# A change to a kernel

A Trainium2 kernel in Tile for eight cores. Each change is traced through the code before it is run; then its result is given, and at the end why.

## The inputs

From the reference program:

~~~python
D_MODEL = 1024
BATCH = 1
SEQ = 256
DEPTH = 1
CHUNK = 64
Q_BLOCK = 128
EPS = 1e-6
D_ATTN = D_MODEL // 2
HEAD_DIM = 64
N_HEADS = D_ATTN // HEAD_DIM
N_IDX_HEADS = 4
IDX_DIM = 64
TOPK_MAX = 256
D_POOL = D_MODEL // 2
POOL_WINDOWS = (2, 4, 8, 16)
N_POOL_GROUPS = len(POOL_WINDOWS)
POOL_GROUP_DIM = D_POOL // N_POOL_GROUPS
N_BRANCH = 2
N_EXPERTS = 32
TOP_K_EXPERTS = 4
D_EXPERT = D_MODEL
SWIGLU_LIMIT = 7.0
SWIGLU_ALPHA = 1.702
_WIDTHS = (D_ATTN, D_ATTN, D_ATTN, N_IDX_HEADS * IDX_DIM, IDX_DIM, N_IDX_HEADS, D_POOL, N_BRANCH * D_MODEL)
D_IN_PROJ = sum(_WIDTHS)
SPLIT_OFFSETS = tuple(int(v) for v in np.cumsum(_WIDTHS)[:-1])
kernel_name = "hybrid_dsa_pool_moe_block"
_drawn_inputs = setup_float32
def setup_float32(seed: int = 0) -> dict:
    key = jax.random.key(0)
    ks = jax.random.split(key, 20)
    f32 = jnp.float32
    nrm = lambda k, shape, s: jax.random.normal(k, shape, f32) * s
    return {
        "x": nrm(ks[0], (BATCH, SEQ, D_MODEL), 1.0),
        "attn_norm_g": 1.0 + nrm(ks[1], (DEPTH, D_MODEL), 0.05),
        "w_in": nrm(ks[2], (DEPTH, D_MODEL, D_IN_PROJ), D_MODEL ** -0.5),
        "q_norm_g": 1.0 + nrm(ks[3], (DEPTH, HEAD_DIM), 0.05),
        "k_norm_g": 1.0 + nrm(ks[4], (DEPTH, HEAD_DIM), 0.05),
        "pool_w": nrm(ks[5], (DEPTH, N_POOL_GROUPS, POOL_GROUP_DIM, POOL_GROUP_DIM), POOL_GROUP_DIM ** -0.5),
        "pool_b": nrm(ks[6], (DEPTH, D_POOL), 0.02),
        "pool_scale": 1.0 + nrm(ks[7], (DEPTH, D_POOL), 0.05),
        "w_branch_attn": nrm(ks[8], (DEPTH, D_ATTN, D_MODEL), D_ATTN ** -0.5),
        "w_branch_pool": nrm(ks[9], (DEPTH, D_POOL, D_MODEL), D_POOL ** -0.5),
        "w_out": nrm(ks[10], (DEPTH, D_MODEL, D_MODEL), D_MODEL ** -0.5),
        "ffn_norm_g": 1.0 + nrm(ks[11], (DEPTH, D_MODEL), 0.05),
        "router_w": nrm(ks[12], (DEPTH, D_MODEL, N_EXPERTS), D_MODEL ** -0.5),
        "router_b": nrm(ks[13], (DEPTH, N_EXPERTS), 0.01),
        "expert_w1": nrm(ks[14], (DEPTH, N_EXPERTS, D_MODEL, 2 * D_EXPERT), D_MODEL ** -0.5),
        "expert_b1": nrm(ks[15], (DEPTH, N_EXPERTS, 2 * D_EXPERT), 0.02),
        "expert_w2": nrm(ks[16], (DEPTH, N_EXPERTS, D_EXPERT, D_MODEL), D_EXPERT ** -0.5),
        "expert_b2": nrm(ks[17], (DEPTH, N_EXPERTS, D_MODEL), 0.02),
    }
def setup_float32(seed=0):
    import zlib
    import numpy as np
    out = dict(_drawn_inputs(seed))
    spreads = {}
    factors = {'q_norm_g': 4.13, 'k_norm_g': 3.072, 'expert_b1': 5.503, 'expert_b2': 6.362}
    for name, (base, spread) in spreads.items():
        noise = np.random.default_rng([zlib.crc32(name.encode()), seed]).standard_normal(out[name].shape)
        drawn = base * np.exp(spread * noise) if base else spread * noise
        out[name] = __import__('jax').numpy.asarray(drawn.astype(out[name].dtype))
    for name, factor in factors.items():
        out[name] = (out[name] * factor).astype(out[name].dtype)
    return out
def setup_inputs():
    return {k: jnp.asarray(v).astype(jnp.bfloat16) for k, v in setup_float32(0).items()}
~~~

## The kernel

This version passes the check below.

~~~python
import ml_dtypes
import numpy as np
import concourse.bass as bass
from concourse import mybir
from concourse.kernels.custom_comms.mesh import (
    tile_mesh_allgather_device,
    tile_mesh_alltoall_device,
)
F32 = mybir.dt.float32
BF = mybir.dt.bfloat16
F16 = mybir.dt.float16
ACT = mybir.ActivationFunctionType
ALU = mybir.AluOpType
AX = mybir.AxisListType
GROUPS = [list(range(8))]
EIGHT = ("core_a", "core_b", "hbm")
S = 256
D = 1024
CAP = 64
NEG = -1.0e30
ZAP = -3.0e38
RING = 25
AHEAD = 5
def input_shard_spec():
    return {
        "pool_w": (None, ("core_a", "core_b"), None, "hbm"),
        "pool_b": (None, EIGHT),
        "pool_scale": (None, EIGHT),
        "w_branch_attn": (None, None, EIGHT),
        "w_branch_pool": (None, None, EIGHT),
        "w_out": (None, None, ("core_a", "core_b")),
        "ffn_norm_g": (None, ("core_a", "core_b")),
        "router_w": (None, ("core_a", "core_b"), None),
        "expert_w1": (None, EIGHT, None, None),
        "expert_b1": (None, EIGHT, None),
        "expert_w2": (None, EIGHT, None, None),
        "expert_b2": (None, EIGHT, None),
    }
def _tables():
    t = np.arange(S)
    pool = np.zeros((4, S, S), np.float32)
    for g, w in enumerate((2, 4, 8, 16)):
        lo = np.maximum(t + 1 - w, 0)
        cnt = (t + 1 - lo).astype(np.float32)
        s = t[:, None]
        inside = (s >= lo[None]) & (s <= t[None])
        pool[g] = np.where(inside, 1.0 / cnt[None], 0.0) - np.eye(S, dtype=np.float32)
    adm = np.zeros((8, S), np.float32)
    for c in range(8):
        adm[c, (c // 2 + 1) * 64:] = NEG
    consts = np.zeros((128, 128 + 128 + 64), np.float32)
    consts[:, 0:128] = np.eye(128)
    consts[:, 128:256] = np.triu(np.ones((128, 128)), 1)
    consts[:, 256:320] = np.arange(64)[None]
    hot = np.zeros((5, 2, 4, CAP), np.float32)
    for e in range(4):
        hot[e, 0, e] = 1.0
        hot[e, 1, e] = 2.0
    hot[4, 0] = 1.0
    one = np.concatenate([np.zeros((1, D)), np.ones((1, D))], 1)
    b16 = ml_dtypes.bfloat16
    return pool.astype(np.float16), adm, consts.astype(b16), hot.reshape(5, -1).astype(b16), one.astype(b16)
def kernel(tc, ins, outs):
    nc = tc.nc
    pool_np, adm_np, consts_np, hot_np, one_np = _tables()
    pool_tab = nc.inline_tensor(pool_np, name="pool_tab")
    adm_tab = nc.inline_tensor(adm_np, name="adm_tab")
    const_tab = nc.inline_tensor(consts_np, name="const_tab")
    hot_tab = nc.inline_tensor(hot_np, name="hot_tab")
    one_tab = nc.inline_tensor(one_np, name="one_tab")
    sp_pid = nc.sync.partition_id()
    act_pid = nc.scalar.partition_id()
    dve_pid = nc.vector.partition_id()
    pe_pid = nc.tensor.partition_id()
    with (
        tc.tile_pool(name="ring", bufs=RING) as ring,
        tc.tile_pool(name="big", bufs=8) as bigp,
        tc.tile_pool(name="sb", bufs=1) as sb,
        tc.tile_pool(name="tmp", bufs=1) as tmp,
        tc.tile_pool(name="ps", bufs=7, space=bass.MemoryType.PSUM) as psp,
        tc.tile_pool(name="psw", bufs=1, space=bass.MemoryType.PSUM) as pswp,
        tc.manual_schedule(
            engines={mybir.EngineType.PE, mybir.EngineType.Activation, mybir.EngineType.DVE}
        ),
    ):
        def bank(name):
            return psp.tile([128, 512], F32, name=name, tag="bank")
        def big(shape, dt, name):
            return bigp.tile(shape, dt, name=name, tag="big")
        onesb = sb.tile([128, 384], BF, name="onesb")
        nc.vector.memset(onesb[:], 1.0)
        warm = sb.tile([1, 2], F32, name="warm")
        nc.vector.memset(warm[:], 0.0)
        nc.scalar.activation(warm[:, 1:2], warm[:, 0:1], ACT.Exp)
        pwarm = pswp.tile([128, 512], F32, name="pwarm")
        def keep_warm(n, cols=256):
            for _ in range(n):
                nc.tensor.matmul(
                    pwarm[:, 0:cols], onesb[:, 0:128], onesb[:, 0:cols], start=True, stop=True, skip_group_check=True
                )
        keep_warm(26, 128)
        xs = big([128, 2, D], BF, "xs")
        consts = sb.tile([128, 320], BF, name="consts")
        g1 = sb.tile([128, 8], BF, name="g1")
        nc.sync.dma_start(out=consts[:, 0:128], in_=const_tab[:, 0:128])
        nc.sync.dma_start(out=xs[:, 0, :], in_=ins["x"][0, 0:128, :])
        nc.sync.dma_start(out=xs[:, 1, :], in_=ins["x"][0, 128:256, :])
        nc.sync.dma_start(out=g1[:], in_=ins["attn_norm_g"][0].rearrange("(p k) -> p k", k=8))
        win = ins["w_in"][0].rearrange("(p k) c -> p k c", k=8)
        widx = sb.tile([128, 8, 324], BF, name="widx")
        nc.sync.dma_start(out=widx[:], in_=win[:, :, 1536:1860])
        adm = sb.tile([32, S], F32, name="adm")
        nc.sync.dma_start(out=adm[:], in_=adm_tab[bass.ds(sp_pid, 1), :].to_broadcast([32, S]))
        wqkvu = sb.tile([128, 8, 320], BF, name="wqkvu")
        nc.sync.dma_start(out=wqkvu[:, :, 0:64], in_=win[:, :, bass.ds(sp_pid * 64, 64)])
        nc.sync.dma_start(out=wqkvu[:, :, 64:128], in_=win[:, :, bass.ds(sp_pid * 64 + 512, 64)])
        nc.sync.dma_start(out=wqkvu[:, :, 128:192], in_=win[:, :, bass.ds(sp_pid * 64 + 1024, 64)])
        nc.sync.dma_start(out=wqkvu[:, :, 192:320], in_=win[:, :, bass.ds((sp_pid // 2) * 128 + 1860, 128)])
        ptab = sb.tile([128, 2, S], F16, name="ptab")
        nc.sync.dma_start(
            out=ptab[:],
            in_=pool_tab[bass.ds(sp_pid // 2, 1), :, :].rearrange("o (a p) t -> p (o a) t", p=128),
        )
        small = sb.tile([64, 4], BF, name="small")
        poolw = sb.tile([128, 64], BF, name="poolw")
        nc.sync.dma_start(out=poolw[:], in_=ins["pool_w"][0, 0])
        nc.sync.dma_start(out=consts[:, 128:320], in_=const_tab[:, 128:320])
        nc.gpsimd.dma_start(out=small[:, 0:1], in_=ins["q_norm_g"][0].unsqueeze(1))
        nc.gpsimd.dma_start(out=small[:, 1:2], in_=ins["k_norm_g"][0].unsqueeze(1))
        nc.gpsimd.dma_start(out=small[:, 2:3], in_=ins["pool_b"][0].unsqueeze(1))
        nc.gpsimd.dma_start(out=small[:, 3:4], in_=ins["pool_scale"][0].unsqueeze(1))
        wg = sb.tile([128, 8, 2, 128], BF, name="wg")
        nc.sync.dma_start(out=wg[:, :, 0, :], in_=win[:, :, bass.ds(sp_pid * 128 + 2372, 128)])
        nc.sync.dma_start(out=wg[:, :, 1, :], in_=win[:, :, bass.ds(sp_pid * 128 + 3396, 128)])
        wba = sb.tile([64, 8, 128], BF, name="wba")
        wbp = sb.tile([64, 8, 128], BF, name="wbp")
        nc.sync.dma_start(out=wba[:], in_=ins["w_branch_attn"][0].rearrange("(r p) c -> p r c", p=64))
        nc.sync.dma_start(out=wbp[:], in_=ins["w_branch_pool"][0].rearrange("(r p) c -> p r c", p=64))
        wo = sb.tile([128, 8, 256], BF, name="wo")
        nc.sync.dma_start(out=wo[:], in_=ins["w_out"][0].rearrange("(k p) c -> p k c", p=128))
        xown = sb.tile([128, 256], BF, name="xown")
        sp_half = sp_pid % 2
        nc.sync.dma_start(
            out=xown[:],
            in_=ins["x"][0, bass.ds(sp_half * 128, 128), bass.ds((sp_pid // 2) * 256, 256)],
        )
        rw = sb.tile([128, 2, 32], BF, name="rw")
        nc.gpsimd.dma_start(out=rw[:], in_=ins["router_w"][0].rearrange("(j p) e -> p j e", p=128))
        g2c = sb.tile([128, 2], BF, name="g2c")
        nc.gpsimd.dma_start(out=g2c[:], in_=ins["ffn_norm_g"][0].rearrange("(j p) -> p j", p=128))
        g2r = sb.tile([128, 256], BF, name="g2r")
        nc.gpsimd.dma_start(out=g2r[:], in_=ins["ffn_norm_g"][:, :].to_broadcast([128, 256]))
        rbr = sb.tile([128, 32], BF, name="rbr")
        nc.gpsimd.dma_start(out=rbr[:], in_=ins["router_b"][:, :].to_broadcast([128, 32]))
        b1 = sb.tile([5, 2 * D], BF, name="b1")
        b2 = sb.tile([4, D], BF, name="b2")
        hot = sb.tile([5, 2, 4, CAP], BF, name="hot")
        nc.gpsimd.dma_start(out=b1[0:4, :], in_=ins["expert_b1"][0])
        nc.gpsimd.dma_start(out=b1[4:5, :], in_=one_tab[:, :])
        nc.gpsimd.dma_start(out=b2[0:4, :], in_=ins["expert_b2"][0])
        nc.gpsimd.dma_start(out=hot[:].rearrange("p t e c -> p (t e c)"), in_=hot_tab[:, :])
        w1 = ins["expert_w1"]
        w2 = ins["expert_w2"]
        stages = [("w1", 0), ("w1", 1), ("w1", 2), ("w2", 0), ("w1", 3), ("w2", 1)]
        stream = [(kind, i, k) for kind, i in stages for k in range(8)]
        chunks = {}
        issued = []
        def load_chunk(key):
            kind, e, k = key
            if kind == "w1":
                t = ring.tile([128, 2, D], BF, name="chunk", tag="chunk")
                for j in range(2):
                    track(nc.sync.dma_start(
                        out=t[:, j, :], in_=w1[0, e, k * 128:(k + 1) * 128, j * D:(j + 1) * D]
                    ))
            else:
                t = ring.tile([128, 2, 4, 256], BF, name="chunk", tag="chunk")
                q, h = k // 2, k % 2
                for j in range(2):
                    track(nc.sync.dma_start(
                        out=t[:, j],
                        in_=w2[0, 2 * e + j, h * 512:(h + 1) * 512, q * 256:(q + 1) * 256].rearrange(
                            "(k p) c -> p k c", p=128
                        ),
                    ))
            chunks[key] = t
        def track(i):
            if len(issued) >= AHEAD:
                tc.add_manual_dep(
                    i.ins,
                    issued[-AHEAD].ins.name,
                    mybir.DependencyInfo(mybir.DependencyClass.Sync, mybir.DependencyReason.DATA),
                    reason="keep few weight loads in flight",
                )
            issued.append(i)
        for key in stream[:RING]:
            load_chunk(key)
        identb = consts[:, 0:128]
        tri = consts[:, 128:256]
        iota = consts[:, 256:320]
        identf = sb.tile([128, 128], F32, name="identf")
        ident16 = sb.tile([128, 128], F16, name="ident16")
        onesf = sb.tile([128, 128], F32, name="onesf")
        mhalf = sb.tile([128, 4], F32, name="mhalf")
        nc.gpsimd.memset(mhalf[:], -0.5)
        nc.gpsimd.memset(onesf[:], 1.0)
        g1f = sb.tile([128, 8], F32, name="g1f")
        nc.scalar.copy(g1f[:], g1[:])
        nc.vector.tensor_copy(identf[:], identb)
        hi = big([128, 8, S], BF, "hi")
        lo = big([128, 8, S], BF, "lo")
        ss = sb.tile([128, 2], F32, name="ss")
        junk = tmp.tile([128, D], BF, name="junk", tag="gm")
        pts = []
        for j in range(4):
            pts.append(psp.tile([128, 2, S], BF, name="xT", tag="bank"))
        for a in range(2):
            for k in range(8):
                nc.tensor.transpose(
                    pts[k // 2][:, k % 2, a * 128:(a + 1) * 128],
                    xs[:, a, :].rearrange("p (c k) -> p k c", k=8)[:, k, :],
                    identb,
                )
        for a in range(2):
            nc.vector.scalar_tensor_tensor(
                junk[:], xs[:, a, :], 1.0, xs[:, a, :], op0=ALU.mult, op1=ALU.mult, accum_out=ss[:, a:a + 1]
            )
        msq = sb.tile([128, 2], F32, name="msq")
        rs = sb.tile([128, 2], F32, name="rs")
        nc.vector.tensor_scalar(msq[:], ss[:], 1.0 / D, 1e-6, op0=ALU.mult, op1=ALU.add)
        nc.gpsimd.tensor_tensor(rs[:], msq[:], mhalf[:, 0:2], op=ALU.pow)
        for k in range(8):
            nc.scalar.activation(hi[:, k, :], pts[k // 2][:, k % 2, :], ACT.Copy, scale=g1f[:, k:k + 1])
        own = sb.tile([128, 2, 8, 32], BF, name="own")
        nc.scalar.copy(own[:, 0], hi[:, :, bass.ds(act_pid * 32, 32)])
        diag = sb.tile([128, 2, 128], F32, name="diag")
        for k in range(8):
            nc.vector.scalar_tensor_tensor(
                lo[:, k, :], pts[k // 2][:, k % 2, :], g1f[:, k:k + 1], hi[:, k, :], op0=ALU.mult, op1=ALU.subtract
            )
        nc.vector.tensor_copy(own[:, 1], lo[:, :, bass.ds(dve_pid * 32, 32)])
        for a in range(2):
            nc.vector.tensor_scalar(diag[:, a, :], identf[:], rs[:, a:a + 1], None, op0=ALU.mult)
        pik = bank("pik")
        n = 0
        for k in range(8):
            for hl in (hi, lo):
                for c in range(2):
                    nc.tensor.matmul(
                        pik[c * 64:(c + 1) * 64, 0:S], widx[:, k, 256:320], hl[:, k, :], start=n == 0, stop=n == 15,
                        skip_group_check=True,
                    )
                n += 1
            keep_warm(1, 128)
        piq = bank("piq")
        for t in range(2):
            n = 0
            for j in range(2):
                for k in range(8):
                    nc.tensor.matmul(
                        piq[:, t * 32:(t + 1) * 32], widx[:, k, t * 128:(t + 1) * 128], own[:, j, k, :],
                        start=n == 0, stop=n == 15,
                    )
                    n += 1
        piw = bank("piw")
        n = 0
        for j in range(2):
            for k in range(8):
                nc.tensor.matmul(
                    piw[0:32, 0:4], own[:, j, k, :], widx[:, k, 320:324], start=n == 0, stop=n == 15
                )
                n += 1
        ik = sb.tile([128, S], F32, name="ik")
        nc.scalar.copy(ik[:], pik[:, 0:S])
        iq = sb.tile([128, 2, 32], F32, name="iq")
        nc.vector.tensor_copy(iq[:].rearrange("p a c -> p (a c)"), piq[:, 0:64])
        iw = sb.tile([32, 4], F32, name="iw")
        nc.vector.tensor_copy(iw[:], piw[0:32, 0:4])
        pb = bank("rsb")
        nc.tensor.matmul(pb[:, 0:S], onesf[:], diag[:].rearrange("p a c -> p (a c)"), start=True, stop=True)
        rsb = sb.tile([128, S], F32, name="rsb_s")
        relu = big([32, 4, S], F32, "relu")
        pd = [bank("pd0"), bank("pd1")]
        for t in range(2):
            for r in range(2):
                nc.tensor.matmul(
                    pd[r][0:32, t * S:(t + 1) * S], iq[r * 64:(r + 1) * 64, t, :], ik[r * 64:(r + 1) * 64, :],
                    start=True, stop=True,
                )
                nc.scalar.activation(relu[:, 2 * t + r, :], pd[r][0:32, t * S:(t + 1) * S], ACT.Relu)
        nc.scalar.copy(rsb[:], pb[:, 0:S])
        score = sb.tile([32, S], F32, name="score")
        nc.vector.tensor_scalar(score[:], relu[:, 0, :], iw[:, 0:1], None, op0=ALU.mult)
        for h in range(1, 4):
            nc.vector.scalar_tensor_tensor(
                score[:], relu[:, h, :], iw[:, h:h + 1], score[:], op0=ALU.mult, op1=ALU.add
            )
        nc.vector.tensor_tensor(score[:], score[:], rsb[0:32, :], op=ALU.mult)
        nc.vector.tensor_tensor(score[:], score[:], adm[:], op=ALU.add)
        top8 = sb.tile([32, 8, 8], F32, name="top8")
        for r in range(8):
            nc.vector.max(top8[:, r, :], score[:])
            nc.vector.match_replace(score[:], top8[:, r, :], score[:], ZAP)
        mask = sb.tile([32, S], BF, name="mask")
        nc.vector.tensor_scalar(mask[:], score[:], ZAP, NEG, op0=ALU.not_equal, op1=ALU.mult)
        maskg = big([32, 8, S], BF, "maskg")
        tile_mesh_allgather_device(
            tc, maskg[:], mask[:], "R p f -> S p R f", replica_groups=GROUPS, stream="mask"
        )
        nc.gpsimd.tensor_copy(ident16[:], identb)
        smallf = sb.tile([64, 4], F32, name="smallf")
        nc.gpsimd.tensor_copy(smallf[:], small[:])
        gqk = sb.tile([64, 1], F32, name="gqk")
        nc.gpsimd.tensor_tensor(gqk[:], smallf[:, 0:1], smallf[:, 1:2], op=ALU.mult)
        pbs = sb.tile([64, 1], F32, name="pbs")
        nc.gpsimd.tensor_tensor(pbs[:], smallf[:, 2:3], smallf[:, 3:4], op=ALU.mult)
        g2f = sb.tile([128, 2], F32, name="g2f")
        nc.gpsimd.tensor_copy(g2f[:], g2c[:])
        rwg = sb.tile([128, 2, 32], F32, name="rwg")
        for j in range(2):
            nc.gpsimd.tensor_scalar(rwg[:, j, :], rw[:, j, :], g2f[:, j:j + 1], 1.0, op0=ALU.mult, op1=ALU.mult)
        qk = sb.tile([128, 2, 2, 64], F32, name="qk")
        v = sb.tile([128, 2, 64], F16, name="v")
        u = sb.tile([128, 2, 128], F16, name="u")
        qs = sb.tile([128, 4], F32, name="qs")
        junk4 = tmp.tile([128, 64], F32, name="junk4")
        pps = [bank("pqkvu0"), bank("pqkvu1")]
        for a in range(2):
            pp = pps[a]
            n = 0
            for k in range(8):
                for hl in (hi, lo):
                    nc.tensor.matmul(
                        pp[:, 0:320], hl[:, k, a * 128:(a + 1) * 128], wqkvu[:, k, :], start=n == 0, stop=n == 15
                    )
                    n += 1
            nc.scalar.mul(u[:, a, :], pp[:, 192:320], rs[:, a:a + 1])
            nc.scalar.mul(qk[:, a].rearrange("p a c -> p (a c)"), pp[:, 0:128], rs[:, a:a + 1])
            for b in range(2):
                nc.scalar.activation(
                    junk4[:], qk[:, a, b, :], ACT.Square, accum_out=qs[:, 2 * a + b:2 * a + b + 1]
                )
            nc.scalar.mul(v[:, a, :], pp[:, 128:192], rs[:, a:a + 1])
        qm = sb.tile([128, 4], F32, name="qm")
        nc.gpsimd.tensor_scalar(qm[:], qs[:], 1.0 / 64, 1e-6, op0=ALU.mult, op1=ALU.add)
        qr = sb.tile([128, 4], F32, name="qr")
        nc.gpsimd.tensor_tensor(qr[:], qm[:], mhalf[:], op=ALU.pow)
        gt = sb.tile([128, 2, S], F32, name="gt")
        pgs = [bank("pg0"), bank("pg1")]
        def gate(b, ks):
            for k in ks:
                for j, hl in enumerate((hi, lo)):
                    nc.tensor.matmul(
                        pgs[b][:, 0:S], wg[:, k, b, :], hl[:, k, :], start=k == 0 and j == 0, stop=k == 7 and j == 1,
                        skip_group_check=True,
                    )
        gate(0, range(0, 4))
        ppl = bank("ppl")
        for a in range(2):
            nc.tensor.matmul(ppl[:, 0:S], u[:, a, :], ptab[:, a, :], start=a == 0, stop=a == 1)
        yp = sb.tile([128, S], F16, name="yp")
        nc.scalar.copy(yp[:], ppl[:, 0:S])
        gate(0, range(4, 8))
        ppw = bank("ppw")
        nc.tensor.matmul(ppw[0:64, 0:S], poolw[:], yp[:], start=True, stop=True)
        gate(1, range(0, 4))
        pqT = bank("pqT")
        for a in range(2):
            for b in range(2):
                nc.scalar.mul(qk[:, a, b, :], qk[:, a, b, :], qr[:, 2 * a + b:2 * a + b + 1])
                nc.tensor.transpose(
                    pqT[0:64, b * S + a * 128:b * S + (a + 1) * 128], qk[:, a, b, :], identf[:]
                )
        qkT = sb.tile([64, 2, S], F32, name="qkT")
        nc.scalar.mul(qkT[:, 0, :], pqT[0:64, 0:S], gqk[:])
        nc.scalar.copy(qkT[:, 1, :], pqT[0:64, S:2 * S])
        gate(1, range(4, 8))
        ypo = sb.tile([64, S], F16, name="ypo")
        nc.vector.tensor_scalar(ypo[:], ppw[0:64, 0:S], smallf[:, 3:4], pbs[:], op0=ALU.mult, op1=ALU.add)
        ypg = big([64, 8, S], F16, "ypg")
        tile_mesh_allgather_device(
            tc, ypg[:], ypo[:], "R p f -> S p R f", replica_groups=GROUPS, stream="pool"
        )
        for b in range(2):
            nc.vector.tensor_tensor(gt[:, b, :], pgs[b][:, 0:S], rsb[:], op=ALU.mult)
        pxo = psp.tile([128, 2, 128], BF, name="pxo", tag="bank")
        for j in range(2):
            nc.tensor.transpose(pxo[:, j, :], xown[:, j * 128:(j + 1) * 128], identb)
        xoT = sb.tile([128, 2, 128], F32, name="xoT")
        nc.scalar.copy(xoT[:], pxo[:])
        pls = [bank("pl0"), bank("pl1")]
        for a in range(2):
            nc.tensor.matmul(
                pls[a][:, 0:S], qkT[:, 0, a * 128:(a + 1) * 128], qkT[:, 1, :], start=True, stop=False,
                skip_group_check=True,
            )
        keep_warm(14)
        for a in range(2):
            for b in range(4):
                nc.tensor.matmul(
                    pls[a][b * 32:(b + 1) * 32, 0:S], identb[0:32, 0:32], maskg[:, a * 4 + b, :], start=False,
                    stop=b == 3, skip_group_check=True,
                )
        ppt = [
            psp.tile([128, 2, 128], F16, name="ppt0", tag="bank"),
            psp.tile([128, 2, 128], F16, name="ppt1", tag="bank"),
        ]
        mx = sb.tile([128, 2], F32, name="mx")
        nmx = sb.tile([128, 2], F32, name="nmx")
        pe = sb.tile([128, 2, S], F32, name="pe")
        sm = sb.tile([128, 2], F32, name="sm")
        rc = sb.tile([128, 2], F32, name="rc")
        pn = sb.tile([128, 2, S], F16, name="pn")
        pT = sb.tile([128, 2, S], F16, name="pT")
        for a in range(2):
            nc.vector.reduce_max(mx[:, a:a + 1], pls[a][:, 0:S], axis=AX.X)
            nc.vector.tensor_scalar(nmx[:, a:a + 1], mx[:, a:a + 1], -0.125, None, op0=ALU.mult)
            nc.scalar.activation(
                pe[:, a], pls[a][:, 0:S], ACT.Exp, bias=nmx[:, a:a + 1], scale=0.125, accum_out=sm[:, a:a + 1]
            )
        for a in range(2):
            nc.vector.reciprocal(rc[:, a:a + 1], sm[:, a:a + 1])
            nc.vector.tensor_scalar(pn[:, a], pe[:, a], rc[:, a:a + 1], None, op0=ALU.mult)
            for kb in range(2):
                nc.tensor.transpose(ppt[a][:, kb, :], pn[:, a, kb * 128:(kb + 1) * 128], ident16[:])
            dst = pT[:, :, a * 128:(a + 1) * 128]
            if a == 0:
                nc.scalar.copy(dst, ppt[a][:])
            else:
                nc.vector.tensor_copy(dst, ppt[a][:])
            if a == 0:
                keep_warm(2)
        nc.scalar.activation(gt[:].rearrange("p a c -> p (a c)"), gt[:].rearrange("p a c -> p (a c)"), ACT.Tanh, scale=0.5)
        py = bank("py")
        for kb in range(2):
            nc.tensor.matmul(py[0:64, 0:S], v[:, kb, :], pT[:, kb, :], start=kb == 0, stop=kb == 1)
        ya = sb.tile([64, S], F16, name="ya")
        nc.scalar.copy(ya[:], py[0:64, 0:S])
        yag = big([64, 8, S], F16, "yag")
        tile_mesh_allgather_device(
            tc, yag[:], ya[:], "R p f -> S p R f", replica_groups=GROUPS, stream="attn"
        )
        pbp = bank("pbp")
        for r in range(8):
            nc.tensor.matmul(pbp[:, 0:S], wbp[:, r, :], ypg[:, r, :], start=r == 0, stop=r == 7)
        keep_warm(16)
        m2 = sb.tile([128, S], F32, name="m2")
        nc.vector.scalar_tensor_tensor(m2[:], gt[:, 1, :], 1.0, pbp[:, 0:S], op0=ALU.add, op1=ALU.mult)
        pba = bank("pba")
        for r in range(8):
            nc.tensor.matmul(pba[:, 0:S], wba[:, r, :], yag[:, r, :], start=r == 0, stop=r == 7)
        m1 = sb.tile([128, S], F32, name="m1")
        nc.vector.scalar_tensor_tensor(m1[:], gt[:, 0, :], 1.0, pba[:, 0:S], op0=ALU.add, op1=ALU.mult)
        mg = sb.tile([128, S], F16, name="mg")
        nc.vector.tensor_tensor(mg[:], m1[:], m2[:], op=ALU.add)
        mgg = big([128, 8, S], F16, "mgg")
        tile_mesh_allgather_device(
            tc, mgg[:], mg[:], "R p f -> S p R f", replica_groups=GROUPS, stream="merge"
        )
        keep_warm(36)
        pe_half = pe_pid % 2
        pxT = bank("pxT")
        for j in range(2):
            for r in range(8):
                nc.tensor.matmul(
                    pxT[:, j * 128:(j + 1) * 128], wo[:, r, j * 128:(j + 1) * 128],
                    mgg[:, r, bass.ds(pe_half * 128, 128)], start=r == 0, stop=r == 7,
                )
        x2T = sb.tile([128, 2, 128], F32, name="x2T")
        nc.vector.scalar_tensor_tensor(
            x2T[:].rearrange("p a c -> p (a c)"), pxT[:, 0:S], 0.5, xoT[:].rearrange("p a c -> p (a c)"),
            op0=ALU.mult, op1=ALU.add,
        )
        keep_warm(3)
        sqT = sb.tile([128, 2, 128], F32, name="sqT")
        nc.scalar.activation(sqT[:].rearrange("p a c -> p (a c)"), x2T[:].rearrange("p a c -> p (a c)"), ACT.Square)
        prl = bank("prl")
        for j in range(2):
            nc.tensor.matmul(prl[:, 0:32], x2T[:, j, :], rwg[:, j, :], start=j == 0, stop=j == 1)
        for j in range(2):
            nc.tensor.matmul(prl[:, 32:33], sqT[:, j, :], onesf[:, 0:1], start=j == 0, stop=j == 1)
        part = sb.tile([128, 33], F32, name="part")
        nc.vector.tensor_copy(part[:], prl[:, 0:33])
        partg = sb.tile([128, 8, 33], F32, name="partg")
        tile_mesh_allgather_device(
            tc, partg[:], part[:], "R p f -> S p R f", replica_groups=GROUPS, stream="route"
        )
        px = bank("px")
        for r in range(8):
            nc.tensor.matmul(
                px[:, 0:S], mgg[:, r, bass.ds(pe_half * 128, 128)], wo[:, r, :], start=r == 0, stop=r == 7
            )
        x2 = sb.tile([128, 256], F32, name="x2")
        nc.vector.scalar_tensor_tensor(x2[:], px[:, 0:S], 0.5, xown[:], op0=ALU.mult, op1=ALU.add)
        x2s = sb.tile([128, 256], BF, name="x2s")
        nc.vector.tensor_tensor(x2s[:], x2[:], g2r[:], op=ALU.mult)
        x2g = big([128, 8, S], BF, "x2g")
        tile_mesh_allgather_device(
            tc, x2g[:], x2s[:], "R p f -> S p R f", replica_groups=GROUPS, stream="x2"
        )
        keep_warm(20)
        lv = sb.tile([128, 2, 33], F32, name="lv")
        nc.vector.tensor_reduce(lv[:], partg[:].rearrange("p (q a) f -> p a f q", a=2), axis=AX.X, op=ALU.add)
        ms2 = sb.tile([128, 2], F32, name="ms2")
        nc.vector.tensor_scalar(ms2[:], lv[:, :, 32], 1.0 / D, 1e-6, op0=ALU.mult, op1=ALU.add)
        rs2 = sb.tile([128, 2], F32, name="rs2")
        nc.gpsimd.tensor_tensor(rs2[:], ms2[:], mhalf[:, 0:2], op=ALU.pow)
        lg = sb.tile([128, 2, 32], F32, name="lg")
        v8 = sb.tile([128, 2, 8], F32, name="v8")
        nv = sb.tile([128, 2], F32, name="nv")
        ex = sb.tile([128, 2, 32], F32, name="ex")
        sel = sb.tile([128, 2, 32], F32, name="sel")
        den = sb.tile([128, 2], F32, name="den")
        for a in range(2):
            nc.vector.scalar_tensor_tensor(
                lg[:, a, :], lv[:, a, 0:32], rs2[:, a:a + 1], rbr[:], op0=ALU.mult, op1=ALU.add
            )
            nc.vector.max(v8[:, a, :], lg[:, a, :])
            nc.vector.tensor_scalar(sel[:, a, :], lg[:, a, :], v8[:, a, 3:4], None, op0=ALU.is_ge)
        selown = sb.tile([128, 2, 4], BF, name="selown")
        nc.vector.tensor_copy(selown[:], sel[:, :, bass.ds(dve_pid * 4, 4)])
        ppos = bank("ppos")
        nc.tensor.matmul(ppos[:, 0:4], tri, selown[:, 0, :], start=True, stop=True)
        nc.tensor.matmul(ppos[:, 4:8], onesb[:, 0:128], selown[:, 0, :], start=True, stop=False)
        nc.tensor.matmul(ppos[:, 4:8], tri, selown[:, 1, :], start=False, stop=True)
        pos = sb.tile([128, 8], F32, name="pos")
        nc.vector.scalar_tensor_tensor(
            pos[:], selown[:].rearrange("p a c -> p (a c)"), -1000.0, ppos[:, 0:8], op0=ALU.mult, op1=ALU.add
        )
        nc.vector.tensor_scalar(pos[:], pos[:], 1000.0, None, op0=ALU.add)
        nc.vector.tensor_scalar(nv[:], v8[:, :, 0], -1.0, None, op0=ALU.mult)
        keep_warm(6)
        P = sb.tile([128, 2, 4, CAP], F16, name="P")
        for a in range(2):
            for e in range(4):
                nc.vector.tensor_scalar(
                    P[:, a, e, :], iota, pos[:, a * 4 + e:a * 4 + e + 1], rs2[:, a:a + 1],
                    op0=ALU.is_equal, op1=ALU.mult,
                )
        for a in range(2):
            nc.scalar.activation(ex[:, a, :], lg[:, a, :], ACT.Exp, bias=nv[:, a:a + 1])
        hg = big([128, 8, 4, CAP], BF, "hg")
        pgt = []
        for k2 in range(4):
            pgt.append(bank("pgt"))
        for a in range(2):
            for k2 in range(4):
                for kk in range(2):
                    nc.tensor.matmul(
                        pgt[k2][:, kk * S:(kk + 1) * S], x2g[:, 2 * k2 + a, kk * 128:(kk + 1) * 128],
                        P[:, a].rearrange("p e c -> p (e c)"), start=a == 0 and kk == 0, stop=a == 1,
                        skip_group_check=True,
                    )
        for k2 in range(4):
            dst = hg[:, 2 * k2:2 * k2 + 2].rearrange("p k e c -> p (k e c)")
            if k2 % 2 == 0:
                nc.scalar.copy(dst, pgt[k2][:])
            else:
                nc.vector.tensor_copy(dst, pgt[k2][:])
        nc.vector.tensor_tensor(ex[:], ex[:], sel[:], op=ALU.mult)
        nc.vector.tensor_reduce(den[:], ex[:], axis=AX.X, op=ALU.add)
        nc.vector.reciprocal(den[:], den[:])
        comb = sb.tile([128, 2, 4], F32, name="comb")
        for a in range(2):
            nc.vector.tensor_scalar(
                comb[:, a, :], ex[:, a, bass.ds(dve_pid * 4, 4)], den[:, a:a + 1], 0.5, op0=ALU.mult, op1=ALU.mult
            )
        PwT = sb.tile([128, 2, 2, 128], F16, name="PwT")
        pw = sb.tile([128, 2, 2, 2, CAP], F16, name="pw")
        for pair in range(2):
            for a in range(2):
                for j in range(2):
                    e = 2 * pair + j
                    nc.gpsimd.tensor_scalar(
                        pw[:, pair, a, j, :], iota, pos[:, a * 4 + e:a * 4 + e + 1], comb[:, a, e:e + 1],
                        op0=ALU.is_equal, op1=ALU.mult,
                    )
        def scatter_matrix(pair):
            ppw2 = psp.tile([128, 2, 128], F16, name="ppw2", tag="bank")
            for a in range(2):
                nc.tensor.transpose(ppw2[:, a, :], pw[:, pair, a].rearrange("p e c -> p (e c)"), ident16[:])
            nc.scalar.copy(PwT[:, pair], ppw2[:])
        loaded = [RING]
        act = {}
        ob = big([128, 2, D], BF, "ob")
        ysb = big([128, 8, 256], BF, "ysb")
        def load_next():
            if loaded[0] < len(stream):
                load_chunk(stream[loaded[0]])
                loaded[0] += 1
        def expert_in(e):
            pgu = [bank("pgate"), bank("plin")]
            for h in range(2):
                for nn in range(8):
                    nc.tensor.matmul(
                        pgu[h][:, nn * CAP:(nn + 1) * CAP], b1[:, h * D + nn * 128:h * D + (nn + 1) * 128],
                        hot[:, 0, e, :], start=nn == 0, stop=False, skip_group_check=True,
                    )
            for k in range(8):
                wt = chunks[("w1", e, k)]
                for h in range(2):
                    for nn in range(8):
                        nc.tensor.matmul(
                            pgu[h][:, nn * CAP:(nn + 1) * CAP], wt[:, h, nn * 128:(nn + 1) * 128], hg[:, k, e, :],
                            start=False, stop=k == 7, skip_group_check=True,
                        )
                load_next()
                if e == 3:
                    keep_warm(2)
            gm = tmp.tile([128, 512], F32, name="gm", tag="gm")
            th = tmp.tile([128, 512], F32, name="th")
            ln = tmp.tile([128, 512], F32, name="ln")
            at = tmp.tile([128, 512], BF, name="at", bufs=3)
            halves = [slice(0, 256), slice(256, 512)]
            for c in halves:
                nc.vector.tensor_scalar(gm[:, c], pgu[0][:, c], 7.0, None, op0=ALU.min)
                nc.scalar.activation(th[:, c], gm[:, c], ACT.Tanh, scale=0.851)
            for c in halves:
                nc.vector.tensor_scalar(ln[:, c], pgu[1][:, c], -6.0, 8.0, op0=ALU.max, op1=ALU.min)
                nc.vector.tensor_tensor(ln[:, c], ln[:, c], gm[:, c], op=ALU.mult)
                nc.vector.scalar_tensor_tensor(at[:, c], th[:, c], 1.0, ln[:, c], op0=ALU.add, op1=ALU.mult)
            act[e] = at
        def expert_out(pair, q):
            po = bank("po")
            for j in range(2):
                nc.tensor.matmul(
                    po[j * 64:(j + 1) * 64, 0:256], hot[0:4, 1, 2 * pair + j, :], b2[:, q * 256:(q + 1) * 256],
                    start=True, stop=False, skip_group_check=True,
                )
            for h in range(2):
                wt = chunks[("w2", pair, 2 * q + h)]
                for kk in range(4):
                    k = 4 * h + kk
                    for j in range(2):
                        nc.tensor.matmul(
                            po[j * 64:(j + 1) * 64, 0:256], act[2 * pair + j][:, k * CAP:(k + 1) * CAP], wt[:, j, kk, :],
                            start=False, stop=k == 7, skip_group_check=True,
                        )
                load_next()
            nc.scalar.copy(ob[:, pair, q * 256:(q + 1) * 256], po[:, 0:256])
        def scatter(pyy, pair, q):
            for a in range(2):
                nc.tensor.matmul(
                    pyy[a][:, 0:256], PwT[:, pair, a, :], ob[:, pair, q * 256:(q + 1) * 256],
                    start=pair == 0, stop=pair == 1, skip_group_check=True,
                )
        expert_in(0)
        expert_in(1)
        expert_in(2)
        scatter_matrix(0)
        for q in range(4):
            expert_out(0, q)
        expert_in(3)
        scatter_matrix(1)
        for q in range(4):
            pyy = [bank("pyy0"), bank("pyy1")]
            scatter(pyy, 0, q)
            expert_out(1, q)
            scatter(pyy, 1, q)
            nc.scalar.copy(ysb[:, 2 * q, :], pyy[0][:, 0:256])
            nc.vector.tensor_copy(ysb[:, 2 * q + 1, :], pyy[1][:, 0:256])
        yr = big([128, 8, 256], BF, "yr")
        tile_mesh_alltoall_device(
            tc, yr[:], ysb[:], "R p S f -> S p R f", replica_groups=GROUPS, stream="y"
        )
        keep_warm(24)
        psum = bank("psum")
        for r in range(8):
            nc.tensor.matmul(psum[:, 0:S], identb, yr[:, r, :], start=r == 0, stop=r == 7)
        fin = sb.tile([128, S], BF, name="fin")
        nc.vector.tensor_tensor(fin[:], psum[:, 0:S], x2[:], op=ALU.add)
        fing = big([128, 8, 256], BF, "fing")
        tile_mesh_allgather_device(
            tc, fing[:], fin[:], "R p f -> S p R f", replica_groups=GROUPS, stream="fin"
        )
        fv = fing[:].rearrange("p (q a) f -> p a q f", a=2)
        for a in range(2):
            eng = nc.sync if a == 0 else nc.scalar
            eng.dma_start(
                out=outs[0][0, a * 128:(a + 1) * 128, :].rearrange("p (q f) -> p q f", q=4), in_=fv[:, a]
            )
~~~

## The check

Each version is built for the chip and then run in the instruction-level simulator with its race detector on. The run must end, and the outputs must be finite and agree with the reference within bounds. A version can fail by a data race, a semaphore race, a deadlock, NaN or inf, wrong values, a read of memory that it has not written, or a refusal by the build. The simulator fills memory that was never written with NaN and refuses most reads of bytes that still belong to an earlier tile. Tile gives a tile its slot at its first write; tiles of one tag take their slots in the order in which the code first writes them, while other ready work may be reordered; a deadlock over slots is found when the kernel is built. The race detector takes semaphore waits and drains, with what follows from them, as order. Queue order serves between TensorE's matmuls and transposes, except in the row-tile case below; on another engine it does not order a compute instruction's write after an earlier compute instruction's read, whatever the distance. It also counts as data races, when nothing orders them, two engines on one PSUM bank and 32-partition quadrant, reads included; two matmuls from different row tiles of one tiling mode into one bank and quadrant; and two Pool instructions in which different Q7 cores both read or both write the same 16 partitions, the cores being counted from each operand's start partition. A wait on an engine's compute instruction covers its earlier compute instructions. Most reads of SBUF or PSUM bytes last written under another tensor's name are refused, padding included.

## Change 1, to the kernel above

~~~diff
--- before.py
+++ after.py
@@ -565,6 +565,13 @@
             nc.vector.tensor_scalar(
                 comb[:, a, :], ex[:, a, bass.ds(dve_pid * 4, 4)], den[:, a:a + 1], 0.5, op0=ALU.mult, op1=ALU.mult
             )
+        pcnt = bank("pcnt")
+        for a in range(2):
+            nc.tensor.matmul(pcnt[0:32, 0:4], onesb[:, 0:32], selown[:, a, :], start=a == 0, stop=a == 1)
+        most = sb.tile([1, 1], F32, name="most")
+        nc.vector.reduce_max(most[:], pcnt[0:1, 0:4], axis=AX.X)
+        mosti = sb.tile([1, 1], mybir.dt.int32, name="mosti")
+        nc.vector.tensor_copy(mosti[:], most[:])
         PwT = sb.tile([128, 2, 2, 128], F16, name="PwT")
         pw = sb.tile([128, 2, 2, 2, CAP], F16, name="pw")
         for pair in range(2):
@@ -584,6 +591,80 @@
         act = {}
         ob = big([128, 2, D], BF, "ob")
         ysb = big([128, 8, 256], BF, "ysb")
+        hall = big([128, 8, S], BF, "hall")
+        aall = big([128, 8, S], BF, "aall")
+        wbuf = big([128, 8, 2, 128], BF, "wbuf")
+        yov = big([128, 2, D], BF, "yov")
+        nc.gpsimd.memset(yov[:], 0.0)
+        def overflow():
+            cov = sb.tile([128, 2, 4], F32, name="cov")
+            nc.vector.scalar_tensor_tensor(
+                cov[:].rearrange("p a e -> p (a e)"), pos[:], CAP - 0.5, comb[:].rearrange("p a e -> p (a e)"),
+                op0=ALU.is_ge, op1=ALU.mult,
+            )
+            drs = sb.tile([128, 2, 128], F16, name="drs")
+            for a in range(2):
+                nc.vector.tensor_scalar(drs[:, a, :], identb, rs2[:, a:a + 1], None, op0=ALU.mult)
+            for k in range(8):
+                ph = bank("ph")
+                for a in range(2):
+                    nc.tensor.matmul(
+                        ph[:, a * 128:(a + 1) * 128], x2g[:, 2 * (k // 2) + a, (k % 2) * 128:(k % 2 + 1) * 128],
+                        drs[:, a, :], start=True, stop=True,
+                    )
+                nc.scalar.copy(hall[:, k, :], ph[:, 0:S])
+            hgate = tmp.tile([128, 512], F32, name="hgate", tag="gm")
+            htanh = tmp.tile([128, 512], F32, name="htanh", tag="th")
+            hlin = tmp.tile([128, 512], F32, name="hlin", tag="ln")
+            for e in range(4):
+                for nn in range(8):
+                    for h in range(2):
+                        c = h * D + nn * 128
+                        nc.sync.dma_start(
+                            out=wbuf[:, :, h, :], in_=w1[0, e, :, c:c + 128].rearrange("(k p) c -> p k c", p=128)
+                        )
+                    pg = bank("pgu")
+                    for h in range(2):
+                        c = h * D + nn * 128
+                        for j in range(4):
+                            nc.tensor.matmul(
+                                pg[:, h * S + j * CAP:h * S + (j + 1) * CAP], b1[:, c:c + 128], hot[:, 0, e, :],
+                                start=h == 0 and j == 0, stop=False, skip_group_check=True,
+                            )
+                        for k in range(8):
+                            nc.tensor.matmul(
+                                pg[:, h * S:(h + 1) * S], wbuf[:, k, h, :], hall[:, k, :],
+                                start=False, stop=k == 7, skip_group_check=True,
+                            )
+                    nc.vector.tensor_scalar(hgate[:, 0:S], pg[:, 0:S], 7.0, None, op0=ALU.min)
+                    nc.scalar.activation(htanh[:, 0:S], hgate[:, 0:S], ACT.Tanh, scale=0.851)
+                    nc.vector.tensor_scalar(hlin[:, 0:S], pg[:, S:2 * S], -6.0, 8.0, op0=ALU.max, op1=ALU.min)
+                    nc.vector.tensor_tensor(hlin[:, 0:S], hlin[:, 0:S], hgate[:, 0:S], op=ALU.mult)
+                    nc.vector.scalar_tensor_tensor(
+                        aall[:, nn, :], htanh[:, 0:S], 1.0, hlin[:, 0:S], op0=ALU.add, op1=ALU.mult
+                    )
+                for q in range(4):
+                    nc.sync.dma_start(
+                        out=wbuf[:].rearrange("p k h c -> p k (h c)"),
+                        in_=w2[0, e, :, q * 256:(q + 1) * 256].rearrange("(k p) c -> p k c", p=128),
+                    )
+                    for a in range(2):
+                        pq = bank("pq")
+                        for j in range(2):
+                            nc.tensor.matmul(
+                                pq[j * 64:(j + 1) * 64, 0:256], hot[0:4, 1, e, :], b2[:, q * 256:(q + 1) * 256],
+                                start=True, stop=False, skip_group_check=True,
+                            )
+                        for k in range(8):
+                            nc.tensor.matmul(
+                                pq[:, 0:256], aall[:, k, a * 128:(a + 1) * 128],
+                                wbuf[:, k].rearrange("p h c -> p (h c)"),
+                                start=False, stop=k == 7, skip_group_check=True,
+                            )
+                        dst = yov[:, a, q * 256:(q + 1) * 256]
+                        nc.vector.scalar_tensor_tensor(
+                            dst, pq[:, 0:256], cov[:, a, e:e + 1], dst, op0=ALU.mult, op1=ALU.add
+                        )
         def load_next():
             if loaded[0] < len(stream):
                 load_chunk(stream[loaded[0]])
@@ -642,9 +723,12 @@
             for a in range(2):
                 nc.tensor.matmul(
                     pyy[a][:, 0:256], PwT[:, pair, a, :], ob[:, pair, q * 256:(q + 1) * 256],
-                    start=pair == 0, stop=pair == 1, skip_group_check=True,
+                    start=False, stop=pair == 1, skip_group_check=True,
                 )
         expert_in(0)
+        load = nc.values_load(mosti[0:1, 0:1], min_val=0, max_val=S)
+        with tc.If(load > CAP):
+            overflow()
         expert_in(1)
         expert_in(2)
         scatter_matrix(0)
@@ -654,6 +738,11 @@
         scatter_matrix(1)
         for q in range(4):
             pyy = [bank("pyy0"), bank("pyy1")]
+            for a in range(2):
+                nc.tensor.matmul(
+                    pyy[a][:, 0:256], identb, yov[:, a, q * 256:(q + 1) * 256], start=True, stop=False,
+                    skip_group_check=True,
+                )
             scatter(pyy, 0, q)
             expert_out(1, q)
             scatter(pyy, 1, q)
~~~

### Trace

1. The diff, in order:
 - `pcnt` [32,4] goes into a `bank` slot, with `most` F32 [1,1] and `mosti` int32 [1,1] in `sb`.
 - `hall`, `aall`, `wbuf` and `yov` join tag `big`. A Pool memset writes `yov`.
 - `overflow()` adds `cov` and `drs` in `sb`, three tmp tiles on tags gm, th and ln, banks `ph`, `pgu` and `pq`, and DMAs into `wbuf`.
 - `scatter` loses `start=pair == 0`.
 - `values_load` and `tc.If(load > CAP)` follow `expert_in(0)`.
 - An identity matmul of `yov` now opens each `pyy` bank.

2. Count. `onesb[:, 0:32]` is K=128, M=32, and `selown[:, a, :]` is bf16 with N=4. Trip a=0 starts and a=1 stops, so each output row holds four expert counts. Row 0 is written before `nc.vector.reduce_max(most[:], pcnt[0:1, 0:4]...)`. One PSUM input is legal for VectorE. Counts up to 256 are exact in fp32 and in the int32 copy, and they fit `max_val=S`.

3. Does `pcnt` find a bank? The last first-writes before it are prl, px, ppos and four pgt, which is seven. `pcnt` is the eighth and takes prl's slot, last read by `tensor_copy(part[:]...)`, far earlier. No cycle forms. The reader of `pcnt` needs only work that precedes it.

4. Tag `big`. Every tile is at most 4096 bytes: `wbuf` is 8*2*128*2 = 4096, `hall` and `aall` are 8*256*2 = 4096, and `yov` is 2*1024*2 = 4096. By first write the order is xs, hi, lo, relu, maskg, ypg, yag, mgg, x2g, hg, yov, hall, wbuf, aall, ob, ysb, yr, fing. Does a new tile wait on something still needed? By yov's first write, hi and lo had their last read in the gate matmuls, relu, maskg and ypg are finished, and yag and mgg were read by the `pba` and `px` matmuls. By yr's, x2g had its last reader in the gather or the If; by fing's, hg had its last read in `expert_in(3)`. All of these end before the new first write.

5. SBUF space is tight and needs bytes, with each tile rounded up to 32.
 - ring is 25*4096 = 102400 and big is 32768, together 135168.
 - tmp is gm 2048, junk4 256, th 2048, ln 2048 and at 3*1024, which is 9472. The overflow tiles reuse gm, th and ln through their `tag=`.
 - sb from `onesb` through `hot` is 34688. Through `mask` it is 42304, through `qr` 44576, through `pT` 54944, through `sqT` 60064, through `pos` 64128, and with P, comb, PwT, pw and fin 67744.
 - The old total is 212384.
 - New are most 32, mosti 32, cov 32 and drs 2*128*2 = 512, which is 608. The new total is 212992.
 The Trainium skill's SBUF page gives 224 KiB less 16 KiB of descriptor scratch, about 208 KiB, and 208 KiB is 212992. The sum lands exactly on that limit. It fits by the printed numbers, but any unseen constant of the builder or helper would exceed it. This remains a real risk, not a shown failure.

6. The hall step. `ph[:, a*128:(a+1)*128]` receives x2g slice transposed times diag(rs2). Feature block k reads `x2g[:, 2*(k//2)+a, (k%2)*128...]`: k=0 reads core rows 0 and 1 at columns 0:128, k=3 reads rows 2 and 3 at 128:256, and k=7 reads rows 6 and 7. That is the same layout as hg. The second start clears bits but not the finished data of a=0, as the skill's PSUM page states, so the copy reads both halves.

7. The `pg` bank. Only h=0, j=0 starts, clearing the bits of the whole bank over 128 partitions. The other seven bias pieces find clear bits and overwrite; together they cover columns 0:512. The K=128 matmuls then add over 256 columns per h. The bias row tile is K=5 at row 0 and the layout of `hot` is the same as in `expert_in`. Activation halves read `pg[:, 0:S]` and `pg[:, S:2*S]`; each DVE instruction has at most one PSUM input.

8. The `pq` bank. Each j starts on partitions 0-63 and 64-127, which are disjoint quadrants, so neither clears the other. The full 128-row matmuls find every bit set and add. Both bias matmuls use rows from 0, so no second row tile appears.

9. Does `wbuf` race? DMAs rewrite it each nn while PE reads it. Both go through the same tile, so Tile adds the WAR wait and the DMA completion wait. The untracked DMAs skip only the AHEAD throttle. The 16 loads per expert plus four w2 loads need no ring slot.

10. Routing values. `cov` is comb where pos >= 63.5. Slots 0..63 are served by `iota`, so position 63 is below and 64 is above. Unselected tokens have pos of at least 1000, but `comb` is zero there through `ex*sel`. The factors 0.5 and `hot[.,1]`=2 match the normal path.

11. The If. Loads issued in `expert_in(0)` for chunks 25 to 32 wait on matmuls of that call and on earlier loads, all before the branch. Chunks after it wait on PE work after it, so no chunk waits for a slot freed in the block. With 256*4/32 = 32 expected tokens per expert and a passing CAP of 64, the branch is probably not taken. Nothing outside reads hall, aall, wbuf, cov or drs, so skipping leaves no unwritten read; `yov` is written by `nc.gpsimd.memset(yov[:], 0.0)` beforehand. Whether a branch is accepted inside `manual_schedule` is decided in code not printed.

12. The `pyy` change. At each q, `identb` times yov starts both banks over all 128 partitions and columns 0:256. Pair 0 and pair 1 add with start False. The separate banks pyy0 and pyy1 cannot clear each other. Peak banks are two pyy plus rotating po, under seven. With yov zero, the sum equals the old one. Pool's memset and the pw writes all start at partition 0, so cores keep their own 16 partitions.

13. Weighing. No ordering, written-bit or value fault was found. The riskiest new access is the read of `yov` after a skipped branch, closed by the memset. What remains is a build refusal: SBUF filled to the last byte of 212992, or the branch under manual scheduling. Both rest on unseen parts, so the forecast is a pass with that reserve.

Verdict before the run: it passes the check (chance of passing: 66 in 100).

### Result

The version was refused by the build.

~~~text
ValueError: Not enough space for pool "tmp" with 9.25 kb per partition, max_allocated=0 in MemoryType.SB. There was 9.09375 kb per partition left
Pool allocated at kernel.py:79
~~~

## Trying a fix

Step 5: its 9472 bytes for `tmp` are the message's 9.25 kb; 9.09375 kb left is 9312, so 160 are missing, likely an unprinted reservation. Of the 608 added to `sb`, `drs` takes 512. It dies before `htanh` is written, so tag `th` can hold it.

~~~diff
--- before.py
+++ after.py
@@ -603,5 +603,5 @@
                 op0=ALU.is_ge, op1=ALU.mult,
             )
-            drs = sb.tile([128, 2, 128], F16, name="drs")
+            drs = tmp.tile([128, 2, 128], F16, name="drs", tag="th")
             for a in range(2):
                 nc.vector.tensor_scalar(drs[:, a, :], identb, rs2[:, a:a + 1], None, op0=ALU.mult)
~~~

The pool `sb` shrinks by 512 bytes and tag `th` keeps its 2048, so 9824 bytes remain for the 9472 of `tmp`, a margin of 352. `drs` waits for the last read of `th` in `expert_in(0)`, and `htanh` waits for the hall matmuls; both lie earlier, so no cycle forms. The size refusal could have hidden a refusal of `values_load` or `tc.If` under `manual_schedule`, the main reserve. Chance of passing: 66 in 100.

The patched version passed the check.

The run confirms that the pools now fit and that nothing else in the check objects, so `values_load` and `tc.If` are accepted under `manual_schedule`; it was not run on a chip. The patch cures the fault for the check and keeps the whole change. In exchange `drs` and `htanh` share one slot of tag `th`. What takes the 160 bytes stays a guess at unprinted reservations.

## Why change 1 failed

The rule is the builder's: all SBUF pools open at the same time have to fit together in the bytes it leaves per partition, and each tag of a pool keeps its own `bufs` slots, sized to its largest tile. The Trainium skill's SBUF page gives only an approximate usable size, so a sum equal to it proves nothing. Before the change the printed pools came to 212384. If the same 160 bytes were already taken there, which the message does not show, 448 bytes of real room were left; the change asked for 608.

On a chip. The build refuses this version, so no program exists and nothing reaches a chip.

The trace in hindsight. Step 5 did the right sum: a recount gives the same 67744, 608 and 212992. It went wrong in the reading: "It fits by the printed numbers". The page gives approximately 208 KiB, and the step treated that as an exact limit with every byte free for the four printed pools. A sum with zero bytes spare leaves no room for any reserve, as the step itself noted.

Step 13 then called this "a build refusal" resting on unseen parts and still forecast a pass at 66. The printed code showed that the change consumed all 608 bytes of apparent slack, which made refusal the first risk to rank. The exact 160 bytes could not be read from the printed lines.

Step 13's other reserve, the branch under `manual_schedule`, did not come true: the patched version keeps the branch and passes. Whether its body computes correctly when taken is not shown by the printed results.

To carry over. When a change adds a tag to an SBUF pool, or enlarges a tag's largest tile or its `bufs`, in a kernel near the SBUF limit, add up all pools open at the same time with padding and compare the growth with the former slack. A total that lands exactly on an approximate limit should be forecast as a likely refusal.
